# A change to a kernel

A Trainium2 kernel in Tile for eight cores. Each change is traced through the code before it is run; then its result is given, and at the end why.

## The inputs

From the reference program:

~~~python
D_MODEL = 1024
BATCH = 1
SEQ = 1024
DEPTH = 1
MEM_TOKENS = 256
N_MEM_HEADS = 4
DH_MEM = 128
MEM_WIDTH = N_MEM_HEADS * DH_MEM
N_DIFF_HEADS = 8
DH_DIFF = 64
DIFF_Q_WIDTH = N_DIFF_HEADS * 2 * DH_DIFF
DIFF_V_WIDTH = N_DIFF_HEADS * 2 * DH_DIFF
Q_BLOCK = 128
POOL_WINDOWS = (2, 4, 8, 16)
POOL_GROUPS = len(POOL_WINDOWS)
POOL_GROUP_WIDTH = 128
POOL_WIDTH = POOL_GROUPS * POOL_GROUP_WIDTH
N_BRANCHES = 3
IN_COLS = 2 * DIFF_Q_WIDTH + DIFF_V_WIDTH + POOL_WIDTH + MEM_WIDTH + N_BRANCHES * D_MODEL
D_FF = 2816
CONV_WIDTH = 3
NORM_EPS = 1e-6
kernel_name = "hybrid_diffattn_pool_memxattn_convffn"
_drawn_inputs = setup_float32
def setup_float32(seed: int = 0) -> dict:
    key = jax.random.key(0)
    ks = jax.random.split(key, 24)
    def nrm(k, shape, scale):
        return jax.random.normal(k, shape, jnp.float32) * scale
    def gain(k, n):
        return 1.0 + nrm(k, (DEPTH, n), 0.05)
    return {
        "x": nrm(ks[0], (BATCH, SEQ, D_MODEL), 1.0),
        "mem": nrm(ks[1], (BATCH, MEM_TOKENS, D_MODEL), 1.0),
        "norm_mix_pre": gain(ks[2], D_MODEL),
        "w_in": nrm(ks[3], (DEPTH, D_MODEL, IN_COLS), D_MODEL ** -0.5),
        "lambda_q1": nrm(ks[4], (DEPTH, DH_DIFF), 0.1),
        "lambda_k1": nrm(ks[5], (DEPTH, DH_DIFF), 0.1),
        "lambda_q2": nrm(ks[6], (DEPTH, DH_DIFF), 0.1),
        "lambda_k2": nrm(ks[7], (DEPTH, DH_DIFF), 0.1),
        "subln_g": gain(ks[8], 2 * DH_DIFF),
        "w_attn_branch": nrm(ks[9], (DEPTH, DIFF_V_WIDTH, D_MODEL), DIFF_V_WIDTH ** -0.5),
        "pool_w": nrm(ks[10], (DEPTH, POOL_GROUPS, POOL_GROUP_WIDTH, POOL_GROUP_WIDTH), POOL_GROUP_WIDTH ** -0.5),
        "pool_scale": gain(ks[11], POOL_WIDTH),
        "w_pool_branch": nrm(ks[12], (DEPTH, POOL_WIDTH, D_MODEL), POOL_WIDTH ** -0.5),
        "norm_mem": gain(ks[13], D_MODEL),
        "w_mem_kv": nrm(ks[14], (DEPTH, D_MODEL, 2 * MEM_WIDTH), D_MODEL ** -0.5),
        "w_mem_branch": nrm(ks[15], (DEPTH, MEM_WIDTH, D_MODEL), MEM_WIDTH ** -0.5),
        "w_out": nrm(ks[16], (DEPTH, D_MODEL, D_MODEL), D_MODEL ** -0.5),
        "norm_mix_post": gain(ks[17], D_MODEL),
        "norm_ffn_pre": gain(ks[18], D_MODEL),
        "w_up": nrm(ks[19], (DEPTH, D_MODEL, 2 * D_FF), D_MODEL ** -0.5),
        "conv_w": nrm(ks[20], (DEPTH, CONV_WIDTH, 2 * D_FF), CONV_WIDTH ** -0.5),
        "conv_b": nrm(ks[21], (DEPTH, 2 * D_FF), 0.02),
        "w_down": nrm(ks[22], (DEPTH, D_FF, D_MODEL), D_FF ** -0.5),
        "norm_ffn_post": gain(ks[23], D_MODEL),
    }
def setup_float32(seed=0):
    import zlib
    import numpy as np
    out = dict(_drawn_inputs(seed))
    spreads = {}
    factors = {'lambda_k1': 17.188,
     'lambda_q2': 20.771,
     'norm_mem': 8.0,
     'conv_b': 3.316,
     'subln_g': 8.0,
     'pool_scale': 8.0}
    for name, (base, spread) in spreads.items():
        noise = np.random.default_rng([zlib.crc32(name.encode()), seed]).standard_normal(out[name].shape)
        drawn = base * np.exp(spread * noise) if base else spread * noise
        out[name] = __import__('jax').numpy.asarray(drawn.astype(out[name].dtype))
    for name, factor in factors.items():
        out[name] = (out[name] * factor).astype(out[name].dtype)
    return out
def setup_inputs():
    return {k: jnp.asarray(v).astype(jnp.bfloat16) for k, v in setup_float32(0).items()}
~~~

## The kernel

This version passes the check below. Parts that the changes do not touch are left out, as marked.

~~~python
from concourse import bass, mybir
from concourse.kernels.custom_comms.operand import DstId, remote_transfer
from concourse.libnrt import (TRN2_NUM_CORES_PER_NODE, PhysicalAddress, get_dma_mask_from_physical,
                              logical_to_physical_core_id)
from concourse.masks import make_identity
BF = mybir.dt.bfloat16
F32 = mybir.dt.float32
ALU = mybir.AluOpType
ACTF = mybir.ActivationFunctionType
AX = mybir.AxisListType
S, D, EPS = 1024, 1024, 1e-6
KB = D // 128
PAD = 18
WIN = 146
HW = 130
SLOT = 196
DFF = 2816
NEG = -1.0e30
def input_shard_spec():
    mine = (None, ("core_a", "core_b", "hbm"), None)
    return {"x": mine, "mem": mine}
def kernel(tc, ins, outs):
    nc = tc.nc
    pid = nc.partition_id()
    groups = [list(range(8))]
    DEP = mybir.DependencyInfo(mybir.DependencyClass.Sync, mybir.DependencyReason.DATA)
    ORD = mybir.DependencyInfo(mybir.DependencyClass.NoSync, mybir.DependencyReason.DATA)
    def after(b, a, info=DEP):
        tc.add_manual_dep(b.ins, a.ins.name, info, reason="kernel order")
# ... lines 30 to 38 left out
    V, A, G, T, SY = nc.vector, nc.scalar, nc.gpsimd, nc.tensor, nc.sync
    from contextlib import ExitStack
    with ExitStack() as st:
        cst = st.enter_context(tc.tile_pool(name="cst", bufs=1))
        wts = st.enter_context(tc.tile_pool(name="wts", bufs=9))
        sm = st.enter_context(tc.tile_pool(name="sm", bufs=4))
        psg = st.enter_context(tc.tile_pool(name="psg", bufs=2, space=bass.MemoryType.PSUM))
        psf = st.enter_context(tc.tile_pool(name="psf", bufs=1, space=bass.MemoryType.PSUM))
        psh = st.enter_context(tc.tile_pool(name="psh", bufs=1, space=bass.MemoryType.PSUM))
        pss = ExitStack()
        ps_s = pss.enter_context(tc.tile_pool(name="pss", bufs=2, space=bass.MemoryType.PSUM))
        p1 = ExitStack()
        ph1 = p1.enter_context(tc.tile_pool(name="ph1", bufs=1))
        pe = ExitStack()
        xst = pe.enter_context(tc.tile_pool(name="xst", bufs=1))
        wmk = ph1.tile([128, 2, KB, 128], BF, name="wmk")
        wmq = ph1.tile([128, KB, 128], BF, name="wmq")
        hGm = ph1.tile([128, 8, KB, 34], BF, name="hGm")
        memT = ph1.tile([128, KB, 256], BF, name="memT")
        qT = ph1.tile([128, S], BF, name="qT")
        kT = ph1.tile([128, S], BF, name="kT")
        v = ph1.tile([128, 8, 128], BF, name="v")
        bias = ph1.tile([128, 1024], F32, name="bias")
        ob = ph1.tile([128, 8, 128], BF, name="ob")
        kTm = ph1.tile([128, 256], BF, name="kTm")
        vm = ph1.tile([128, 2, 128], BF, name="vm")
        qTm = ph1.tile([128, 512], BF, name="qTm")
        Pm = ph1.tile([128, 4, 256], BF, name="Pm")
        PTm = ph1.tile([128, 2, 512], BF, name="PTm")
        wu_p = ph1.tile([128, KB, 512], BF, name="wu_p")
        hw = ph1.tile([128, KB, WIN], BF, name="hw")
        u = ph1.tile([128, 4, WIN], F32, name="u")
        cnt = ph1.tile([128, 32], F32, name="cnt")
        cnt0 = ph1.tile([128, 32], F32, name="cnt0")
        ic = ph1.tile([128, 4, HW], F32, name="ic")
        ic0 = ph1.tile([128, 4, 32], F32, name="ic0")
        pp = ph1.tile([128, 4, HW], BF, name="pp")
        wsum = [ph1.tile([128, 4, WIN], F32, name=f"ws{g}") for g in range(2)]
        ptm = ph1.tile([128, HW], F32, name="ptm")
        snd = ph1.tile([128, 8, SLOT], BF, name="snd")
        wg = ph1.tile([128, KB, 384], BF, name="wg")
        parts = ((0, 1), (1, 2), (2, 4), (4, 6), (6, 8))
        hG = [ph1.tile([128, 8, b - a, 128], BF, name=f"hG{p}") for p, (a, b) in enumerate(parts)]
        hk = [hG[p][:, :, k - a] for p, (a, b) in enumerate(parts) for k in range(a, b)]
        snd2 = [ph1.tile([128, 8, n, HW], BF, name=f"snd2{n}") for n in (1, 2)]
# ... lines 84 to 86 left out
        xo = xst.tile([128, D], BF, name="xo")
        XC = 624
        SY.dma_start(out=xo[:, 0:XC], in_=x[:, 0:XC])
        A.dma_start(out=xo[:, XC:D], in_=x[:, XC:D])
        xm = xst.tile([32, D], BF, name="xm")
        gcA = [cst.tile([8, 128], BF, name=f"gcA{j}") for j in range(2)]
        A.dma_start(out=gcA[0][:], in_=ins["norm_mix_pre"][0, :].rearrange("(b p) -> b p", p=128))
        warmw = xst.tile([128, 512], BF, name="warmw")
        V.memset(warmw[:], 0.0)
        pw0 = psf.tile([128, 512], F32, name="pw0", tag="f")
        def warm(n, w=512):
            for _ in range(n):
                m = T.matmul(pw0[:, 0:w], lhsT=warmw[:, 0:128], rhs=warmw[:, 0:w], start=True, stop=True)
            return m
        wm0 = warm(5)
        ident = cst.tile([128, 128], BF, name="ident")
        make_identity(nc, ident[:])
        mhalf = cst.tile([128, 1], F32, name="mhalf")
        G.memset(mhalf[:], -0.5)
        i8 = cst.tile([128, 8], F32, name="i8")
        G.iota(i8[:], pattern=[[1, 8]], base=0, channel_multiplier=0, allow_small_or_imprecise_dtypes=True)
        epst = cst.tile([128, 1], F32, name="epst")
        V.memset(epst[:], EPS)
        A.preload_act_table_set("natural_log_exp_and_others")
        wqkv = xst.tile([128, 2, KB, 128], BF, name="wqkv")
        for j in range(2):
            SY.dma_start(out=wqkv[:, j], in_=w_in[:, :, bass.ds(pid * 128 + j * 1024, 128)])
        SY.dma_start(out=xm[:], in_=ins["mem"][0, :, :])
        SY.dma_start(out=gcA[1][:], in_=ins["norm_mem"][0, :].rearrange("(b p) -> b p", p=128))
        def rstd_col(ss, scale, name, eps=EPS):
            if eps is not None:
                a = sm.tile([128, 1], F32, name=name + "_a", tag="rs_a")
                G.tensor_scalar(a[:], ss, scale, eps, op0=ALU.mult, op1=ALU.add)
                ss = a[:]
            b = sm.tile([128, 1], F32, name=name + "_b", tag="rs_b")
            G.tensor_tensor(b[:], ss, mhalf[:], op=ALU.pow)
            return b
        hmask = cst.tile([128, 1], F32, name="hmask")
        V.tensor_scalar(hmask[:], i8[:, bass.ds(pid, 1)], 1.0, None, op0=ALU.min)
        gcp = cst.tile([128, 16], F32, name="gcp")
        tp = psh.tile([128, 1024], BF, name="tpva", tag="h")
# ... lines 128 to 133 left out
        jk = xn = xst.tile([128, D], BF, name="xn")
        ssa = sm.tile([128, 2], F32, name="ssa")
# ... lines 136 to 138 left out
        rsl = sm.tile([128, 1], F32, name="rsl")
        A.activation(rsl[:], ssa[:, 0:1], ACTF.Ln, scale=1.0 / D, bias=ssa[:, 1:2])
        rso = sm.tile([128, 1], F32, name="rso")
        A.activation(rso[:], rsl[:], ACTF.Exp, scale=-0.5)
        dro = xst.tile([128, 128], BF, name="dro")
        V.tensor_scalar(dro[:], ident[:], rso[:], None, op0=ALU.mult)
        tpx = []
        for n, (a, b) in enumerate(((0, 1), (1, 2), (2, 4), (4, 8))):
            t = ps_s.tile([128, 8, 128], F32, name=f"tpx{n}", tag="S") if n < 2 else psg.tile([128, 4, 128], F32, name=f"tpx{n}", tag="g")
# ... lines 148 to 151 left out
        tpm = psh.tile([128, KB, 36], F32, name="tpm", tag="h")
# ... lines 153 to 157 left out
        xTb = cst.tile([128, KB, HW], BF, name="xTb")
        tpo = psf.tile([128, KB, 128], BF, name="tpxo", tag="f")
# ... lines 160 to 165 left out
        hs = [xst.tile([128, b - a, 128], BF, name=f"hs{p}") for p, (a, b) in enumerate(parts)]
        hm_s = xst.tile([128, KB, 34], BF, name="hm_s")
        def own(p):
            a, b = parts[p]
            q = tpx[a][:, 0:b - a]
            if p in (2, 4):
                for k in range(a, b):
                    z = A.activation(hs[p][:, k - a], q[:, k - a], ACTF.Copy, scale=gcp[:, k:k + 1])
            else:
                z = V.tensor_tensor(hs[p][:], q, gx[:, a:b].broadcast_to([128, b - a, 128]), op=ALU.mult)
            return z
# ... lines 177 to 179 left out
        ssm = sm.tile([32, 1], F32, name="ssm")
        jm = xst.tile([32, D], BF, name="jm")
        z = V.tensor_tensor_reduce(jm[:], xm[:], xm[:], 1.0 / D, EPS, op0=ALU.mult, op1=ALU.add, accum_out=ssm[:])
        after(z, last)
        rml = sm.tile([32, 1], F32, name="rml")
        A.activation(rml[:], ssm[:], ACTF.Ln)
        rsm = sm.tile([32, 1], F32, name="rsm")
        z = A.activation(rsm[:], rml[:], ACTF.Exp, scale=-0.5)
        after(A.preload_act_table_set("exp_and_others"), z, ORD)
        drm = xst.tile([32, 32], BF, name="drm")
        V.tensor_scalar(drm[:], ident[0:32, 0:32], rsm[:], None, op0=ALU.mult)
        wv = xst.tile([128, KB, 128], BF, name="wv")
# ... lines 192 to 198 left out
        with tc.collective(replica_groups=groups, shared_outs=[t[:] for t in hG] + [hGm[:]], sems=6) as cc:
            pairs = list(zip(hG + [hGm], hs + [hm_s]))
            def spread(p):
                dst, src = pairs[p]
                cc.remote_dma_broadcast_einops(dst[:].rearrange("p r k t -> p r (k t)"), src[:].rearrange("p k t -> p (k t)"),
                                               remote_sem=cc.sems[p], repeat="R p f -> S p R f")
            for p in range(5):
                spread(p)
            for p in range(5):
                cc.wait_inc(cc.sems[p], 16, acquire=[hG[p][:]])
            spread(5)
            cc.wait_inc(cc.sems[5], 16, acquire=[hGm[:]])
            trig, trig3 = cc.triggers[4], cc.triggers[3]
        for p, (a, b) in enumerate(parts):
# ... lines 213 to 216 left out
        after(SY.dma_start(out=wv[:], in_=w_in[:, :, bass.ds(pid * 128 + 2048, 128)]), trig3)
        bulk = []
        def load(out, in_, first=None, cuts=1, depth=4):
            n = out.shape[1]
            for c in range(cuts):
                a, b = n * c // cuts, n * (c + 1) // cuts
                d = SY.dma_start(out=out[:, a:b], in_=in_[:, a:b])
                if first is not None:
                    after(d, first)
                if len(bulk) >= depth:
                    after(d, bulk[-depth])
                bulk.append(d)
        lamv = cst.tile([128, 4, 64], BF, name="lamv")
# ... lines 230 to 236 left out
        pw = cst.tile([128, 4, 128], BF, name="pw")
        load(pw[:], ins["pool_w"][0, :, :, :].rearrange("g c d -> c g d"))
        gcol = cst.tile([128, 128], BF, name="gcol")
# ... lines 240 to 243 left out
        for nm, src, n in (
            ("subln", ins["subln_g"][0, :], 1),
            ("mix_post", ins["norm_mix_post"][0, :], 8),
            ("ffn_pre", ins["norm_ffn_pre"][0, :], 8),
            ("pool_scale", ins["pool_scale"][0, :], 4),
            ("conv_b", ins["conv_b"][0, :], 44),
# ... lines 250 to 253 left out
        cwr = cst.tile([44, 3, 128], BF, name="cwr")
        after(SY.dma_start(out=cwr[:], in_=ins["conv_w"][0, :, :].rearrange("j (b p) -> b j p", p=128)), trig)
        rcv = cst.tile([128, 8, SLOT], BF, name="rcv")
        rcv2 = cst.tile([128, 24, HW], BF, name="rcv2")
        rcv2v = rcv2[:].rearrange("p (r j) f -> p r j f", r=8)
        slt = cst.tile([128, 8], F32, name="slt")
# ... lines 260 to 262 left out
        sl = cst.tile([128, 1], F32, name="sl")
# ... lines 264 to 272 left out
        ones = cst.tile([128, 128], BF, name="ones")
        z = G.memset(ones[:], 1.0)
        after(z, last)
        pqk = [ps_s.tile([128, 1024], F32, name=f"pqk{j}", tag="S") for j in range(2)]
# ... lines 277 to 290 left out
        for grp in (1, 0):
            ps = psg.tile([128, 4, 128], F32, name=f"psv{grp}", tag="g")
# ... lines 293 to 303 left out
        att = pss.enter_context(tc.tile_pool(name="att", bufs=2, reuse_waits="tile"))
        oss = sm.tile([128, 8], F32, name="oss")
        Pt, Lt, omm, smm, tmx = {}, {}, {}, {}, {}
        def scores(i):
            W = 128 * (i + 1)
            l = sm.tile([128, 2], F32, name=f"l{i}", tag="l")
            Ps, Ss = [], []
            for c in range(2):
                Ss.append(ps_s.tile([128, 1024], F32, name=f"S{i}{c}", tag="S"))
# ... lines 313 to 317 left out
            for c in range(2):
                t = att.tile([128, 1024], F32, name=f"t{i}{c}", tag="t")
                nm = sm.tile([128, 1], F32, name=f"nm{i}{c}", tag="nm")
                tmx[i] = V.tensor_tensor_reduce(t[:, 0:W], Ss[c][:, 0:W], bias[:, 896 - 128 * i:1024], -1.0, 3.0e38,
                                       op0=ALU.add, op1=ALU.min, accum_out=nm[:])
                if i > 1:
                    P = att.tile([128, 1024], BF, name=f"P{i}{c}", tag=f"P{c}", bufs=3)
                else:
                    P = att.tile([128, W], BF, name=f"P{i}{c}", tag=f"p{i}{c}", bufs=1)
# ... lines 327 to 329 left out
        CMB = 4
        out, pat, sqr, cmb, atc = {}, {}, {}, {}, {}
        pair = None
        def total(i, behind=None):
            AT, rc = out[i]
            o = psg.tile([128, 512], F32, name=f"o{i}", tag="g")
            for kb in range(i + 1):
                omm[i] = T.matmul(o[:, 0:128], lhsT=AT[:, kb], rhs=v[:, kb], start=(kb == 0), stop=(kb == i))
                if behind is not None:
                    after(omm[i], behind, ORD)
            if i == 1:
                V.tensor_scalar(ob[:, i], o[:, 0:128], rc[:, 0:1], None, op0=ALU.mult)
            else:
                A.activation(ob[:, i], o[:, 0:128], ACTF.Copy, scale=rc[:, 0:1])
            square(i)
        def values(i):
            nonlocal pair
            Ps, l = Pt[i], Lt[i]
            AT = att.tile([128, 8, 128], BF, name=f"AT{i}", tag="AT") if i > 2 else att.tile([128, i + 1, 128], BF, name=f"AT{i}", tag=f"at{i}", bufs=1)
            rc = sm.tile([128, 2], F32, name=f"rc{i}", tag="rc")
            V.reciprocal(rc[:], l[:])
            if i <= CMB:
                W = 128 * (i + 1)
                c1 = sm.tile([128, 1], F32, name=f"cc{i}", tag="cc")
                V.scalar_tensor_tensor(c1[:], l[:, 0:1], nlam[:], rc[:, 1:2], op0=ALU.mult, op1=ALU.mult)
                cmb[i] = V.scalar_tensor_tensor(Ps[0][:, 0:W], Ps[1][:, 0:W], c1[:], Ps[0][:, 0:W], op0=ALU.mult, op1=ALU.add)
                if i > 1:
                    ps = psg.tile([128, 8, 128], BF, name=f"psat{i}", tag="g")
                else:
                    if i == 1:
                        pair = ps_s.tile([128, 2, 8, 128], BF, name=f"psat{i}", tag="S")
# ... lines 361 to 371 left out
            dg = att.tile([128, 2, 128], BF, name=f"dg{i}", tag="dg")
            V.tensor_scalar(dg[:, 0], ident[:], rc[:, 0:1], None, op0=ALU.mult)
            V.tensor_scalar(dg[:, 1], ident[:], rc[:, 1:2], nlam[:], op0=ALU.mult, op1=ALU.mult)
            for q0 in range(0, i + 1, 4):
                q1 = min(i + 1, q0 + 4)
                ps = psg.tile([128, 4, 128], F32, name=f"psat{i}{q0}", tag="g")
# ... lines 378 to 384 left out
            o = psg.tile([128, 512], F32, name=f"o{i}", tag="g")
# ... lines 386 to 389 left out
        def square(i):
            jk = sm.tile([128, 128], BF, name=f"ajk{i}", tag="ajk", bufs=2)
            sqr[i] = V.tensor_tensor_reduce(jk[:], ob[:, i], ob[:, i], 1.0 / 128, EPS, op0=ALU.mult, op1=ALU.add, accum_out=oss[:, i:i + 1])
        fin, pows, obn = {}, {}, {}
        def finish(a, b):
            n = b - a
            rs = sm.tile([128, 8], F32, name=f"ors{a}")
            pows[a] = G.tensor_tensor(rs[:, a:b], oss[:, a:b], mhalf[:].broadcast_to([128, n]), op=ALU.pow)
            obn[a] = V.tensor_tensor(ob[:, a:b], ob[:, a:b], rs[:, a:b].unsqueeze(2).broadcast_to([128, n, 128]), op=ALU.mult)
            tp = (psh if a == 4 else psg).tile([128, 8, 128], BF, name=f"tpa{a}", tag="h" if a == 4 else "g")
            fin[a] = []
            for i in range(a, b):
                fin[a].append(T.transpose(tp[:, i - a], ob[:, i], ident[:]))
            A.activation(snd[:, a:b, 2:HW], tp[:, 0:n], ACTF.Copy, scale=sub8[:])
            c = min(b, 7)
            V.tensor_copy(snd[:, a + 1:c + 1, 0:2], snd[:, a:c, 128:130])
        gl = {}
        def gate(j, behind=None):
            for hh in range(2):
                pool, tag = (psh, "h") if (j, hh) == (2, 1) else (psf, "f")
                ps = pool.tile([128, 4, 128], F32, name=f"psg{j}{hh}", tag=tag)
# ... lines 411 to 424 left out
        lj = cst.tile([128, 64], F32, name="lj")
        ls = cst.tile([128, 2], F32, name="ls")
# ... lines 427 to 430 left out
        le = cst.tile([128, 2], F32, name="le")
        after(A.activation(le[:], ls[:], ACTF.Exp), qev, ORD)
        nlam = cst.tile([128, 1], F32, name="nlam")
        V.scalar_tensor_tensor(nlam[:], le[:, 1:2], -0.2, le[:, 0:1], op0=ALU.add, op1=ALU.subtract)
        pid128 = sm.tile([128, 1], F32, name="pid128")
# ... lines 436 to 445 left out
        for gp in range(2):
            ps = psf.tile([128, 2, 256], F32, name=f"psu{gp}", tag="f")
# ... lines 448 to 473 left out
        gc = cst.tile([128, 128], F32, name="gc")
        tp = psh.tile([128, 1024], BF, name="tpv", tag="h")
        after(T.transpose(tp[:, 0:128], gcol[:], ident[:]), omm[6], ORD)
        V.tensor_copy(gc[:], tp[:, 0:128])
        def col(nm, b):
            return gc[:, rows[nm] + b:rows[nm] + b + 1]
        def cols(nm, b0, b1, w):
            return gc[:, rows[nm] + b0:rows[nm] + b1].unsqueeze(2).broadcast_to([128, b1 - b0, w])
        sub8 = cst.tile([128, 1], F32, name="sub8")
# ... lines 483 to 487 left out
        pssm = ps_s.tile([128, 4, 256], F32, name="pssm", tag="S")
# ... lines 489 to 493 left out
        ps = psh.tile([128, 2, 256], F32, name="pskm", tag="h")
# ... lines 495 to 504 left out
        ps = psf.tile([128, 512], F32, name="psqm", tag="f")
# ... lines 506 to 508 left out
        nmm = sm.tile([128, 4], F32, name="nmm")
        lm = sm.tile([128, 4], F32, name="lm")
# ... lines 511 to 517 left out
        rlm = sm.tile([128, 4], F32, name="rlm")
# ... lines 519 to 530 left out
        tp = psh.tile([128, 2, 512], BF, name="tppm", tag="h")
        for mt in range(2):
            for tt in range(4):
                z = T.transpose(tp[:, mt, tt * 128:(tt + 1) * 128], Pm[:, tt, mt * 128:(mt + 1) * 128], ident[:])
                after(z, omm[0], ORD)
        ptc = V.tensor_copy(PTm[:], tp[:])
        ps = psh.tile([128, 512], F32, name="psom", tag="h")
        for mt in range(2):
            psom = T.matmul(ps[:], lhsT=vm[:, mt], rhs=PTm[:, mt], start=(mt == 0), stop=(mt == 1))
        pr = ps[:].rearrange("p (r j) -> p r j", r=8)
        A.copy(snd[:, :, 130:194], pr)
        A.copy(snd[:, 1:8, 194:196], pr[:, 0:7, 62:64])
        finish(0, 2)
        gate(1)
# ... lines 545 to 552 left out
        yp = cst.tile([128, 4, HW], BF, name="yp")
        ps = ps_s.tile([128, 4, 256], F32, name="psyp", tag="S")
        for g in range(4):
            after(T.matmul(ps[:, g, 0:HW], lhsT=pw[:, g], rhs=pp[:, g], start=True, stop=True), omm[0], ORD)
        z = V.tensor_tensor(yp[:], ps[:, :, 0:HW], cols("pool_scale", 0, 4, HW), op=ALU.mult)
        after(z, ptc, ORD)
        with tc.collective(replica_groups=groups, shared_outs=[rcv[:], rcv2[:]], sems=3) as cc:
            cc.remote_dma_broadcast_einops(rcv2v[:, :, 0], snd2[0][:, :, 0],
                                           remote_sem=cc.sems[0], rearrange="R p S f -> S p R f")
            cc.remote_dma_broadcast_einops(rcv[:], snd[:], remote_sem=cc.sems[1], rearrange="R p S f -> S p R f")
            cc.remote_dma_broadcast_einops(rcv2v[:, :, 1:3].rearrange("p r j f -> p r (j f)"), snd2[1][:].rearrange("p s j f -> p s (j f)"), remote_sem=cc.sems[2], rearrange="R p S f -> S p R f")
            cc.wait_inc(cc.sems[1], 16, acquire=[rcv[:]])
            cc.wait_inc(cc.sems[0], 16, acquire=[rcv2[:]])
            cc.wait_inc(cc.sems[2], 16, acquire=[rcv2[:]])
            after(cc.triggers[0], pooled, ORD)
            sent = cc.triggers[2]
        pss.close()
        p1.close()
        psi = st.enter_context(tc.tile_pool(name="psi", bufs=4, space=bass.MemoryType.PSUM))
        pha = st.enter_context(tc.tile_pool(name="pha", bufs=1, reuse_waits="tile"))
        wtb = st.enter_context(tc.tile_pool(name="wtb", bufs=7, reuse_waits="tile"))
        ph2 = st.enter_context(tc.tile_pool(name="ph2", bufs=1, reuse_waits="tile"))
        gp = gc[:, rows["mix_post"]:rows["mix_post"] + 8]
        gf = cst.tile([128, KB], F32, name="gf")
        G.tensor_tensor(gf[:], gp, gc[:, rows["ffn_pre"]:rows["ffn_pre"] + 8], op=ALU.mult)
        g2 = cst.tile([128, KB], F32, name="g2")
        G.tensor_tensor(g2[:], gp, gp, op=ALU.mult)
        def wtile(name, shape, early):
            return (wts if early else wtb).tile(shape, BF, name=name, tag="w")
        ab, wo = [], []
        for j in range(2):
            ab.append(wtile(f"ab{j}", [128, KB, 512], True))
            load(ab[j][:], w_ab[:, :, j * 512:(j + 1) * 512], cuts=4)
        pb = wtile("pb", [128, 4, D], True)
        load(pb[:], w_pb, cuts=4)
        mb = wtile("mb", [128, 4, D], True)
        load(mb[:], w_mb, cuts=4)
        gpost = ph2.tile([128, 512], BF, name="gpost")
        for j in range(2):
            wo.append(wtile(f"wo{j}", [128, KB, 512], True))
            load(wo[j][:], w_o[:, :, j * 512:(j + 1) * 512], cuts=4)
        wup = []
        for c in range(11):
            t = wtile(f"wup{c}", [128, KB, 2, 256], c < 3 or c == 10)
            for j in range(2):
                load(t[:, :, j], w_up[:, :, j, c * 256:(c + 1) * 256], first=sent if c >= 4 else None, cuts=2, depth=3 if c in (1, 2, 3) else 4)
            wup.append(t)
        for h in range(2):
            for n in range(2):
                SY.dma_start(out=gpost[h * 64:(h + 1) * 64, n * 256:(n + 1) * 256],
                             in_=ins["norm_ffn_post"][0:1, n * 512 + h * 256:n * 512 + (h + 1) * 256].broadcast_to([64, 256]))
        wdn = []
        for c in range(6):
            nk = min(4, 22 - 4 * c)
            t = wtile(f"wdn{c}", [128, 4, D], True)
            load(t[:, 0:nk], w_dn[:, 4 * c:4 * c + nk, :], cuts=nk)
            wdn.append(t)
        cw = cst.tile([128, 3, 44], F32, name="cw")
        tp2 = psg.tile([128, 3, 64], BF, name="tpc", tag="g")
        for j in range(3):
            after(T.transpose(tp2[:, j, 0:44], cwr[:, j, :], ident[0:44, 0:44]), gl[2, 0][-1], ORD)
        V.tensor_copy(cw[:], tp2[:, :, 0:44])
        tot = sm.tile([128, 2], F32, name="tot")
        G.tensor_scalar(tot[:, 0:1], ssa[:, 1:2], -EPS, float(D), op0=ALU.add, op1=ALU.mult)
        G.tensor_tensor(tot[:, 0:1], tot[:, 0:1], ssa[:, 0:1], op=ALU.add)
        thi = sm.tile([128, 1], BF, name="thi")
        G.tensor_copy(thi[:], tot[:, 0:1])
        G.tensor_tensor(tot[:, 1:2], tot[:, 0:1], thi[:], op=ALU.subtract)
        dtot = pha.tile([128, 2, 128], BF, name="dtot")
        for j in range(2):
            V.tensor_scalar(dtot[:, j], ident[:], tot[:, j:j + 1], None, op0=ALU.mult)
        hsq = pha.tile([128, 2, KB], F32, name="hsq")
        G.tensor_tensor(hsq[:], xTb[:, :, 0:2].rearrange("p k t -> p t k"), xTb[:, :, 0:2].rearrange("p k t -> p t k"), op=ALU.mult)
        hsf = sm.tile([128, 2], F32, name="hsf")
        V.tensor_reduce(hsf[:], hsq[:], axis=AX.X, op=ALU.add)
        hsb = sm.tile([128, 2], BF, name="hsb")
        V.tensor_copy(hsb[:], hsf[:])
        xg = pha.tile([128, KB, HW], BF, name="xg")
        G.tensor_tensor(xg[:], xTb[:], cols("ffn_pre", 0, KB, HW), op=ALU.mult)
        gd = cst.tile([128, KB], F32, name="gd")
        G.tensor_scalar(gd[:], gp, 2.0, None, op0=ALU.mult)
        gw2 = pha.tile([128, KB, 128], BF, name="gw2")
        gws = pha.tile([128, KB, 128], BF, name="gws")
        for k in range(KB):
            A.activation(gw2[:, k], ones[:], ACTF.Copy, scale=gd[:, k:k + 1])
            A.activation(gws[:, k], ones[:], ACTF.Copy, scale=g2[:, k:k + 1])
        om = pha.tile([128, 4, HW], BF, name="om")
        rm = rcv[:].rearrange("p (m h) f -> p m h f", h=2)
# ... lines 641 to 643 left out
        mix = ph2.tile([128, KB, HW], BF, name="mix", tag="mix")
        tgv = rcv2[:].rearrange("p (b d) f -> p d b f", b=3)
        for d in range(KB):
            ps = psi.tile([128, 3, HW], F32, name=f"psb{d}", tag="i")
# ... lines 648 to 655 left out
            m3 = ph2.tile([128, 3, HW], BF, name=f"m3{d}", tag="m3", bufs=3)
            V.scalar_tensor_tensor(m3[:], tgv[:, d], 1.0, ps[:], op0=ALU.add, op1=ALU.mult)
            ma = ph2.tile([128, HW], BF, name=f"ma{d}", tag="ma", bufs=3)
            E = V if d > 4 else G
            E.tensor_tensor(ma[:], m3[:, 0], m3[:, 1], op=ALU.add)
            E.tensor_tensor(mix[:, d], ma[:], m3[:, 2], op=ALU.add)
        yb = ph2.tile([128, KB, HW], BF, name="yb")
        sy = ph2.tile([128, KB, HW], BF, name="sy", tag="sy")
        sxy = ph2.tile([128, KB, HW], BF, name="sxy", tag="sxy")
        s_x = psg.tile([128, HW], F32, name="s_x", tag="g")
        s_y = psg.tile([128, HW], F32, name="s_y", tag="g")
# ... lines 667 to 669 left out
        mx = ph2.tile([128, HW], F32, name="mx")
# ... lines 671 to 673 left out
        s_xy = psh.tile([128, HW], F32, name="s_xy", tag="h")
        s_yy = psf.tile([128, HW], F32, name="s_yy", tag="f")
        yf = [ph2.tile([128, 4, HW], BF, name=f"yf{e}") for e in range(2)]
        runs = ((0, 3), (3, 5), (5, 7), (7, 8))
        po = [psi.tile([128, 3, HW], F32, name=f"pso{d0}", tag="i") for d0, d1 in runs]
        def wout(n, d, k0, k1):
            for k in range(k0, k1):
                T.matmul(po[n][:, d - runs[n][0]], lhsT=wo[d // 4][:, k, (d % 4) * 128:(d % 4 + 1) * 128], rhs=mix[:, k],
                         start=(k == 0), stop=(k == KB - 1))
        def wout_evac(n):
# ... lines 684 to 695 left out
            E = G if d1 < 8 else V
# ... lines 697 to 712 left out
        ups = {}
        def up_mm(blk, ps, j, src, k0, k1, start, stop):
            for k in range(k0, k1):
                mm = T.matmul(ps, lhsT=wup[blk // 2][:, k, j, (blk % 2) * 128:(blk % 2 + 1) * 128], rhs=src(k),
                              start=(start and k == k0), stop=(stop and k == k1 - 1))
                ups.setdefault(blk, []).append(mm)
        early = [psi.tile([128, 2, HW], F32, name=f"psf_{b}", tag="i") for b in range(4)]
        for b in range(4):
            up_mm(b // 2, early[b][:, 0], b % 2, lambda k: xg[:, k], 0, KB, True, False)
        def rsqrt_mean(s, nm):
            lv = ph2.tile([128, HW], F32, name=nm + "l")
            a = A.activation(lv[:], s, ACTF.Ln, scale=1.0 / D, bias=epst[:])
            after(a, table, ORD)
            r = ph2.tile([128, HW], F32, name=nm)
            A.activation(r[:], lv[:], ACTF.Exp, scale=-0.5)
            return r, lv
        r1, l1 = rsqrt_mean(s_y[:], "r1")
        r1h = ph2.tile([128, HW], BF, name="r1h")
        A.activation(r1h[:], l1[:], ACTF.Exp, scale=-0.5)
        r1q = ph2.tile([128, HW], F32, name="r1q")
        A.activation(r1q[:], l1[:], ACTF.Exp, scale=-1.0)
        def bc(r, n):
            return r[:].unsqueeze(1).broadcast_to([128, n, HW])
        q1 = ph2.tile([128, HW], F32, name="q1")
# ... lines 737 to 743 left out
        for e in range(2):
            for b in range(4):
                up_mm(b // 2, early[b][:, 0], b % 2, lambda k: yf[e][:, k - 4 * e], 4 * e, 4 * e + 4, False, e == 1)
        l2 = q1
        A.activation(l2[:], q1[:], ACTF.Ln, scale=1.0 / D, bias=epst[:])
        r2 = ph2.tile([128, HW], BF, name="r2")
        r2i = A.activation(r2[:], l2[:], ACTF.Exp, scale=-0.5)
        table2 = A.preload_act_table_set("gelu_apprx_tanh_and_others")
        after(table2, r2i, ORD)
        h2 = ph2.tile([128, KB, HW], BF, name="h2")
        for e in range(2):
            V.tensor_tensor(h2[:, 4 * e:4 * e + 4], yf[e][:], xg[:, 4 * e:4 * e + 4], op=ALU.add)
        eu = ph2.tile([128, 4, HW], F32, name="eu", tag="mix")
        for e in range(2):
# ... lines 758 to 760 left out
        x1 = ph2.tile([128, KB, HW], F32, name="x1", tag="x1")
        G.tensor_tensor(x1[:], yb[:], gp.unsqueeze(2).broadcast_to([128, KB, HW]), op=ALU.mult)
        G.tensor_tensor(x1[:], x1[:], bc(r1, KB), op=ALU.mult)
        G.tensor_tensor(x1[:], x1[:], xTb[:], op=ALU.add)
        act = ph2.tile([128, 22, 128], BF, name="act")
        for c in range(11):
            for tt in range(2):
# ... lines 768 to 770 left out
                else:
                    pool, tag = (((psi, "i"),) * 4 + ((psf, "f"), (psh, "h")))[(blk - 2) % 6]
                    ps = pool.tile([128, 2, HW], F32, name=f"psf{blk}", tag=tag)
                    pj = [ps[:, j] for j in range(2)]
                    for j in range(2):
                        up_mm(blk, pj[j], j, lambda k: h2[:, k], 0, KB, True, True)
                res = []
                for j in range(2):
                    bi = j * 22 + blk
                    t0 = ph2.tile([128, 128], F32, name=f"c0{blk}{j}", tag=f"c0{j}", bufs=3)
                    z = A.activation(t0[:], pj[j][:, 0:128], ACTF.Identity, scale=cw[:, 0, bi:bi + 1], bias=col("conv_b", bi))
                    after(z, table2, ORD)
                    t1 = ph2.tile([128, 128], F32, name=f"c1{blk}{j}", tag=f"c1{j}", bufs=3)
                    V.scalar_tensor_tensor(t1[:], pj[j][:, 1:129], cw[:, 1, bi:bi + 1], t0[:], op0=ALU.mult, op1=ALU.add)
                    t2 = ph2.tile([128, 128], BF, name=f"c2{blk}{j}", tag=f"c2{j}", bufs=4)
                    V.scalar_tensor_tensor(t2[:], pj[j][:, 2:130], cw[:, 2, bi:bi + 1], t1[:], op0=ALU.mult, op1=ALU.add)
                    res.append(t2)
                ge = ph2.tile([128, 128], BF, name=f"ge{blk}", tag="ge", bufs=3)
                gelu = A.activation(ge[:], res[0][:], ACTF.Gelu_apprx_tanh)
                G.tensor_tensor(act[:, blk], ge[:], res[1][:], op=ALU.mult)
        CHANGE = 17
        def between(batch, b):
            for z in batch:
                for u in ups[b]:
                    after(z, u, ORD)
                for c in range(b + 1, 22):
                    for u in ups[c]:
                        after(u, z, ORD)
        x1b = ph2.tile([128, KB, HW], BF, name="x1b", tag="sy")
        G.tensor_copy(x1b[:, :, 0:128], x1[:, :, 2:HW])
        x1t = ph2.tile([128, 2, 512], BF, name="x1t")
        tp = psg.tile([128, 2, 512], BF, name="tpr", tag="g")
        batch = []
        for t in range(2):
            for k in range(4):
                for h in range(2):
                    batch.append(T.transpose(tp[h * 64:(h + 1) * 64, t, k * 128:(k + 1) * 128], x1b[:, k // 2 * 4 + 2 * h + k % 2, t * 64:(t + 1) * 64], ident[:]))
        between(batch, CHANGE)
        for t in range(2):
            A.copy(x1t[:, t], tp[:, t])
        fold = ph2.tile([128, 2, 64], F32, name="fold")
        for h in range(2):
            G.tensor_tensor(fold[:, h], ident[:, 0:64], ident[:, 64:128], op=ALU.add)
        mine = [ph2.tile([128, 512], BF, name="mine0", tag="sxy"), ph2.tile([128, 512], BF, name="mine1", tag="x1b")]
        ff = pha.tile([128, 2, 512], F32, name="ff")
        pd = [psg.tile([128, 512], F32, name="psd0", tag="g"), psg.tile([128, 512], F32, name="psd1", tag="g"),
              psh.tile([128, 512], F32, name="psd2", tag="h")]
        batch = []
        def down(n, k, t, a, b):
            for h in range(2):
                z = T.matmul(pd[n][h * 64:(h + 1) * 64, 0:b - a], lhsT=act[:, k, t * 64:(t + 1) * 64],
                             rhs=wdn[k // 4][:, k % 4].rearrange("p (n h c) -> p h n c", n=2, h=2)[:, h, a // 256:b // 256], start=(k == 0), stop=(k == 21))
                batch.append(z)
            return z
        table3 = A.preload_act_table_set("natural_log_exp_and_others")
        after(table3, gelu, ORD)
        ss3 = sm.tile([128, 3], F32, name="ss3")
        rf = [sm.tile([128, 1], F32, name=f"rf{t}") for t in range(2)]
        pss3 = [psi.tile([128, 2, HW], F32, name=f"pss3{t}", tag="i") for t in range(2)]
        def square(n, t, a, b, behind=None, start=True, stop=True):
            jk = ph2.tile([128, 512], BF, name=f"fjk{n}", tag="fjk", bufs=1)
            z = A.activation(jk[:, 0:b - a], pd[n][:, 0:b - a], ACTF.Square, scale=1.0 / 32, accum_out=ss3[:, n:n + 1])
            after(z, table3, ORD)
            V.tensor_tensor(ff[:, t, a:b], pd[n][:, 0:b - a], gpost[:, a:b], op=ALU.mult)
            m = T.matmul(pss3[t][:, 0, 0:1], lhsT=fold[:].rearrange("p h q -> p (h q)"), rhs=ss3[:, n:n + 1], start=start, stop=stop)
            if behind is not None:
                after(m, behind, ORD)
            return m
        def scale(t):
            rfl = sm.tile([128, 1], F32, name=f"rfl{t}")
            A.activation(rfl[:], pss3[t][:, 0, 0:1], ACTF.Ln, bias=epst[:])
            A.activation(rf[t][:], rfl[:], ACTF.Exp, scale=-0.5)
            for a in (0, 256):
                V.scalar_tensor_tensor(mine[t][:, a:a + 256], ff[:, t, a:a + 256], rf[t][:], x1t[:, t, a:a + 256], op0=ALU.mult, op1=ALU.add)
        for k in range(22):
            down(0, k, 0, 0, 512)
            if k == 7:
                between(batch, CHANGE)
                batch = []
        lastA = batch[-1]
        for k in range(16):
            for n in (1, 2):
                z = down(n, k, 1, (n - 1) * 256, n * 256)
                if 7 <= k < 12:
                    for u in batch[-2:]:
                        after(u, lastA, ORD)
                if k >= 12:
                    after(z, first, ORD)
            if k == 11:
                first = square(0, 0, 0, 512, z)
                scale(0)
        for n in (1, 2):
            for k in range(16, 22):
                z = down(n, k, 1, (n - 1) * 256, n * 256)
        for z2 in batch:
            after(z2, ups[21][-1], ORD)
            after(z2, ups[21][7], ORD)
        square(1, 1, 0, 256, z, True, False)
        square(2, 1, 256, 512, z, False, True)
        scale(1)
        every = [wtb.tile([64, 8, 512], BF, name=f"every{j}", tag="w") for j in range(4)]
        ov = outs[0][0, :, :].rearrange("(r t p) f -> t p r f", t=2, p=64)
        pieces = tuple((t, n * 256, (n + 1) * 256) for t in range(2) for n in range(2))
        with tc.collective(replica_groups=groups, shared_outs=[e[:] for e in every], sems=5) as cc:
            parcels = ((0, 1, 8), (1, 1, 8), (2, 1, 4), (2, 4, 8), (3, 1, 8))
            for arm in tc.SwitchCoreId([mybir.EngineType.Pool, mybir.EngineType.SP, mybir.EngineType.Activation], n=2 * TRN2_NUM_CORES_PER_NODE):
                me = arm.logical % 8
                to = logical_to_physical_core_id(arm.logical - me, arm.node_id_4 & 1, trn_type="TRN2")
                free = [get_dma_mask_from_physical(logical_to_physical_core_id(arm.logical - me + r, arm.node_id_4 & 1, trn_type="TRN2"), to) for r in range(8)]
                engines = [e for e in range(16) if free[me] >> e & 1]
                masks = [sum(1 << e for e in engines[h::2]) for h in range(2)]
                pa = PhysicalAddress.from_phys(to)
                for j, (t, a, b) in enumerate(pieces if me else ()):
                    cc.remote_dma_fused([remote_transfer(
                        dst_ids=[DstId(rid=pa.rid, pnc=pa.pnc)], dma_engine_mask=masks[h], remote_sem=next(cc.sems[n].sem for n, (c, r0, r1) in enumerate(parcels) if c == j and r0 <= me < r1),
                        src=mine[t][h * 64:(h + 1) * 64, a:b], dst=every[j][:, me, h * 256:(h + 1) * 256]) for h in range(2)])
                if me == 0:
                    cc.wait_entry_barrier(synchronizes=[e[:] for e in every])
                    def own(E, t):
                        for h in range(2):
                            E.dma_start(out=outs[0][0, t * 64:(t + 1) * 64, :].rearrange("p (n h c) -> h p n c", n=2, h=2)[h],
                                        in_=mine[t][h * 64:(h + 1) * 64].rearrange("p (n c) -> p n c", n=2))
                    own(SY, 0)
                    for sem, (j, r0, r1) in enumerate(parcels):
                        cc.wait_inc(cc.sems[sem], sum(m.bit_count() for m in free[r0:r1]), acquire=[every[j][:, r0:r1]])
                        SY.dma_start(out=ov[j // 2][:, r0:r1, j % 2 * 512:(j % 2 + 1) * 512], in_=every[j][:, r0:r1])
                    own(A, 1)
~~~

## The check

Each version is built for the chip and then run in the instruction-level simulator with its race detector on. The run must end, and the outputs must be finite and agree with the reference within bounds. A version can fail by a data race, a semaphore race, a deadlock, NaN or inf, wrong values, a read of memory that it has not written, or a refusal by the build. The simulator fills memory that was never written with NaN and refuses most reads of bytes that still belong to an earlier tile. Tile gives a tile its slot at its first write; tiles of one tag take their slots in the order in which the code first writes them, while other ready work may be reordered; a deadlock over slots is found when the kernel is built.

## Change 1, to the kernel above

~~~diff
--- before.py
+++ after.py
@@ -588,6 +588,9 @@
         mb = wtile("mb", [128, 4, D], True)
         load(mb[:], w_mb, cuts=4)
         gpost = ph2.tile([128, 512], BF, name="gpost")
+        gpost4 = ph2.tile([128, 256], BF, name="gpost4")
+        for q in range(4):
+            SY.dma_start(out=gpost4[q * 32:(q + 1) * 32, :], in_=ins["norm_ffn_post"][0:1, q * 256:(q + 1) * 256].broadcast_to([32, 256]))
         for j in range(2):
             wo.append(wtile(f"wo{j}", [128, KB, 512], True))
             load(wo[j][:], w_o[:, :, j * 512:(j + 1) * 512], cuts=4)
@@ -801,97 +804,117 @@
         x1t = ph2.tile([128, 2, 512], BF, name="x1t")
         tp = psg.tile([128, 2, 512], BF, name="tpr", tag="g")
         batch = []
-        for t in range(2):
-            for k in range(4):
-                for h in range(2):
-                    batch.append(T.transpose(tp[h * 64:(h + 1) * 64, t, k * 128:(k + 1) * 128], x1b[:, k // 2 * 4 + 2 * h + k % 2, t * 64:(t + 1) * 64], ident[:]))
+        for k in range(4):
+            for h in range(2):
+                batch.append(T.transpose(tp[h * 64:(h + 1) * 64, 0, k * 128:(k + 1) * 128], x1b[:, k // 2 * 4 + 2 * h + k % 2, 0:64], ident[:]))
+        for u in range(2):
+            for k in range(2):
+                for q in range(4):
+                    batch.append(T.transpose(tp[q * 32:(q + 1) * 32, 1, (2 * u + k) * 128:(2 * u + k + 1) * 128], x1b[:, 2 * q + k, 64 + u * 32:96 + u * 32], ident[:]))
         between(batch, CHANGE)
         for t in range(2):
             A.copy(x1t[:, t], tp[:, t])
         fold = ph2.tile([128, 2, 64], F32, name="fold")
         for h in range(2):
             G.tensor_tensor(fold[:, h], ident[:, 0:64], ident[:, 64:128], op=ALU.add)
+        fold4 = ph2.tile([128, 4, 32], F32, name="fold4")
+        for q in range(4):
+            G.tensor_tensor(fold4[:, q], fold[:, 0, 0:32], fold[:, 0, 32:64], op=ALU.add)
         mine = [ph2.tile([128, 512], BF, name="mine0", tag="sxy"), ph2.tile([128, 512], BF, name="mine1", tag="x1b")]
         ff = pha.tile([128, 2, 512], F32, name="ff")
         pd = [psg.tile([128, 512], F32, name="psd0", tag="g"), psg.tile([128, 512], F32, name="psd1", tag="g"),
               psh.tile([128, 512], F32, name="psd2", tag="h")]
         batch = []
-        def down(n, k, t, a, b):
-            for h in range(2):
-                z = T.matmul(pd[n][h * 64:(h + 1) * 64, 0:b - a], lhsT=act[:, k, t * 64:(t + 1) * 64],
-                             rhs=wdn[k // 4][:, k % 4].rearrange("p (n h c) -> p h n c", n=2, h=2)[:, h, a // 256:b // 256], start=(k == 0), stop=(k == 21))
+        def down(n, k):
+            for h in range(4 if n else 2):
+                if n:
+                    z = T.matmul(pd[n][h * 32:(h + 1) * 32, 0:256], lhsT=act[:, k, 32 + n * 32:64 + n * 32],
+                                 rhs=wdn[k // 4][:, k % 4, h * 256:(h + 1) * 256], start=(k == 0), stop=(k == 21))
+                else:
+                    z = T.matmul(pd[0][h * 64:(h + 1) * 64, :], lhsT=act[:, k, 0:64],
+                                 rhs=wdn[k // 4][:, k % 4].rearrange("p (n h c) -> p h n c", n=2, h=2)[:, h], start=(k == 0), stop=(k == 21))
                 batch.append(z)
             return z
         table3 = A.preload_act_table_set("natural_log_exp_and_others")
         after(table3, gelu, ORD)
         ss3 = sm.tile([128, 3], F32, name="ss3")
-        rf = [sm.tile([128, 1], F32, name=f"rf{t}") for t in range(2)]
-        pss3 = [psi.tile([128, 2, HW], F32, name=f"pss3{t}", tag="i") for t in range(2)]
-        def square(n, t, a, b, behind=None, start=True, stop=True):
+        rf = [sm.tile([128, 1], F32, name=f"rf{n}") for n in range(3)]
+        pss3 = [psi.tile([128, 2, HW], F32, name=f"pss3{n}", tag="i") for n in range(3)]
+        part = (ff[:, 0], ff[:, 1, 0:256], ff[:, 1, 256:512])
+        res3 = (x1t[:, 0], x1t[:, 1, 0:256], x1t[:, 1, 256:512])
+        done = (mine[0][:], mine[1][:, 0:256], mine[1][:, 256:512])
+        def square(n, behind):
+            w = 256 if n else 512
             jk = ph2.tile([128, 512], BF, name=f"fjk{n}", tag="fjk", bufs=1)
-            z = A.activation(jk[:, 0:b - a], pd[n][:, 0:b - a], ACTF.Square, scale=1.0 / 32, accum_out=ss3[:, n:n + 1])
+            z = A.activation(jk[:, 0:w], pd[n][:, 0:w], ACTF.Square, scale=1.0 / 32, accum_out=ss3[:, n:n + 1])
             after(z, table3, ORD)
-            V.tensor_tensor(ff[:, t, a:b], pd[n][:, 0:b - a], gpost[:, a:b], op=ALU.mult)
-            m = T.matmul(pss3[t][:, 0, 0:1], lhsT=fold[:].rearrange("p h q -> p (h q)"), rhs=ss3[:, n:n + 1], start=start, stop=stop)
-            if behind is not None:
-                after(m, behind, ORD)
+            V.tensor_tensor(part[n], pd[n][:, 0:w], gpost4[:] if n else gpost[:], op=ALU.mult)
+            m = T.matmul(pss3[n][:, 0, 0:1], lhsT=(fold4 if n else fold)[:].rearrange("p h q -> p (h q)"), rhs=ss3[:, n:n + 1], start=True, stop=True)
+            after(m, behind, ORD)
+            rfl = sm.tile([128, 1], F32, name=f"rfl{n}")
+            A.activation(rfl[:], pss3[n][:, 0, 0:1], ACTF.Ln, bias=epst[:])
+            A.activation(rf[n][:], rfl[:], ACTF.Exp, scale=-0.5)
+            for a in range(0, w, 256):
+                V.scalar_tensor_tensor(done[n][:, a:a + 256], part[n][:, a:a + 256], rf[n][:], res3[n][:, a:a + 256], op0=ALU.mult, op1=ALU.add)
             return m
-        def scale(t):
-            rfl = sm.tile([128, 1], F32, name=f"rfl{t}")
-            A.activation(rfl[:], pss3[t][:, 0, 0:1], ACTF.Ln, bias=epst[:])
-            A.activation(rf[t][:], rfl[:], ACTF.Exp, scale=-0.5)
-            for a in (0, 256):
-                V.scalar_tensor_tensor(mine[t][:, a:a + 256], ff[:, t, a:a + 256], rf[t][:], x1t[:, t, a:a + 256], op0=ALU.mult, op1=ALU.add)
         for k in range(22):
-            down(0, k, 0, 0, 512)
+            down(0, k)
             if k == 7:
                 between(batch, CHANGE)
                 batch = []
         lastA = batch[-1]
-        for k in range(16):
-            for n in (1, 2):
-                z = down(n, k, 1, (n - 1) * 256, n * 256)
-                if 7 <= k < 12:
-                    for u in batch[-2:]:
-                        after(u, lastA, ORD)
-                if k >= 12:
-                    after(z, first, ORD)
-            if k == 11:
-                first = square(0, 0, 0, 512, z)
-                scale(0)
-        for n in (1, 2):
-            for k in range(16, 22):
-                z = down(n, k, 1, (n - 1) * 256, n * 256)
+        for k in range(22):
+            z = down(1, k)
+            if k >= 20:
+                for u in batch[-4:]:
+                    after(u, lastA, ORD)
+        lastB = z
+        first = lastB
+        for k in range(22):
+            z = down(2, k)
+            if k >= 5:
+                for u in batch[-4:]:
+                    after(u, first, ORD)
+            if k == 10:
+                first = square(0, z)
+            elif k == 14:
+                first = square(1, z)
         for z2 in batch:
             after(z2, ups[21][-1], ORD)
             after(z2, ups[21][7], ORD)
-        square(1, 1, 0, 256, z, True, False)
-        square(2, 1, 256, 512, z, False, True)
-        scale(1)
-        every = [wtb.tile([64, 8, 512], BF, name=f"every{j}", tag="w") for j in range(4)]
-        ov = outs[0][0, :, :].rearrange("(r t p) f -> t p r f", t=2, p=64)
-        pieces = tuple((t, n * 256, (n + 1) * 256) for t in range(2) for n in range(2))
-        with tc.collective(replica_groups=groups, shared_outs=[e[:] for e in every], sems=5) as cc:
-            parcels = ((0, 1, 8), (1, 1, 8), (2, 1, 4), (2, 4, 8), (3, 1, 8))
+        square(2, z)
+        every = [wtb.tile([64, 8, 512], BF, name=f"every{j}", tag="w") for j in range(2)]
+        every += [wtb.tile([64, 4, D], BF, name=f"every{j}", tag="w") for j in range(2, 4)]
+        lone = wtb.tile([64, D], BF, name="lone", tag="w")
+        for u in range(2):
+            for q in range(4):
+                A.copy(lone[u * 32:u * 32 + 32, q * 256:(q + 1) * 256], done[1 + u][q * 32:(q + 1) * 32])
+        def slot(j, r0, r1):
+            return every[j][:, r0:r1] if j < 2 else every[2 + r0 // 4][32 * j - 64:32 * j - 32, r0 % 4:r0 % 4 + r1 - r0]
+        ov = outs[0][0, :, :].rearrange("(r p) f -> p r f", p=128)
+        with tc.collective(replica_groups=groups, shared_outs=[e[:] for e in every], sems=6) as cc:
+            parcels = ((0, 1, 8), (1, 1, 8), (2, 1, 4), (2, 4, 8), (3, 1, 4), (3, 4, 8))
             for arm in tc.SwitchCoreId([mybir.EngineType.Pool, mybir.EngineType.SP, mybir.EngineType.Activation], n=2 * TRN2_NUM_CORES_PER_NODE):
                 me = arm.logical % 8
                 to = logical_to_physical_core_id(arm.logical - me, arm.node_id_4 & 1, trn_type="TRN2")
                 free = [get_dma_mask_from_physical(logical_to_physical_core_id(arm.logical - me + r, arm.node_id_4 & 1, trn_type="TRN2"), to) for r in range(8)]
                 engines = [e for e in range(16) if free[me] >> e & 1]
-                masks = [sum(1 << e for e in engines[h::2]) for h in range(2)]
                 pa = PhysicalAddress.from_phys(to)
-                for j, (t, a, b) in enumerate(pieces if me else ()):
+                for j in range(4 if me else 0):
+                    n, w = (2, 64) if j < 2 else (4, 32)
+                    src = done[0][:, j * 256:(j + 1) * 256] if j < 2 else done[j - 1]
                     cc.remote_dma_fused([remote_transfer(
-                        dst_ids=[DstId(rid=pa.rid, pnc=pa.pnc)], dma_engine_mask=masks[h], remote_sem=next(cc.sems[n].sem for n, (c, r0, r1) in enumerate(parcels) if c == j and r0 <= me < r1),
-                        src=mine[t][h * 64:(h + 1) * 64, a:b], dst=every[j][:, me, h * 256:(h + 1) * 256]) for h in range(2)])
+                        dst_ids=[DstId(rid=pa.rid, pnc=pa.pnc)], dma_engine_mask=sum(1 << e for e in engines[h::n]),
+                        remote_sem=next(cc.sems[i].sem for i, (c, r0, r1) in enumerate(parcels) if c == j and r0 <= me < r1),
+                        src=src[h * w:(h + 1) * w], dst=slot(j, me, me + 1)[:, 0, h * 256:(h + 1) * 256]) for h in range(n)])
                 if me == 0:
                     cc.wait_entry_barrier(synchronizes=[e[:] for e in every])
-                    def own(E, t):
-                        for h in range(2):
-                            E.dma_start(out=outs[0][0, t * 64:(t + 1) * 64, :].rearrange("p (n h c) -> h p n c", n=2, h=2)[h],
-                                        in_=mine[t][h * 64:(h + 1) * 64].rearrange("p (n c) -> p n c", n=2))
-                    own(SY, 0)
+                    for h in range(2):
+                        SY.dma_start(out=outs[0][0, 0:64, :].rearrange("p (n h c) -> h p n c", n=2, h=2)[h],
+                                     in_=mine[0][h * 64:(h + 1) * 64].rearrange("p (n c) -> p n c", n=2))
+                    for u in range(2):
+                        A.dma_start(out=outs[0][0, 64 + u * 32:96 + u * 32, :], in_=lone[u * 32:u * 32 + 32])
                     for sem, (j, r0, r1) in enumerate(parcels):
-                        cc.wait_inc(cc.sems[sem], sum(m.bit_count() for m in free[r0:r1]), acquire=[every[j][:, r0:r1]])
-                        SY.dma_start(out=ov[j // 2][:, r0:r1, j % 2 * 512:(j % 2 + 1) * 512], in_=every[j][:, r0:r1])
-                    own(A, 1)
+                        cc.wait_inc(cc.sems[sem], sum(m.bit_count() for m in free[r0:r1]), acquire=[slot(j, r0, r1)])
+                        f0, f1, p0, p1 = ((0, 512, 0, 64), (512, 1024, 0, 64), (0, 1024, 64, 96), (0, 1024, 96, 128))[j]
+                        SY.dma_start(out=ov[p0:p1, r0:r1, f0:f1], in_=slot(j, r0, r1))
~~~

### Trace

1. The hunks, in order.
 - `gpost4`: new `ph2` tile [128, 256] BF, loaded by four SP DMAs of 32 partitions.
 - `tpr`: token half t=0 keeps two 64-row pieces. Half t=1 becomes 16 transposes into 32-row quadrants.
 - `fold4`: new F32 tile [128, 4, 32], built from `fold`.
 - `down`: n=1 and n=2 become 32 tokens by four feature quarters, where they were 64 tokens by two 256-column ranges.
 - `rf`, `pss3`: three each. `part`, `res3`, `done` are views. `scale` is merged into `square`.
 - Loop order: all of down 0, all of down 1, then down 2, with `square(0)` at k=10 and `square(1)` at k=14.
 - `every`: two [64, 8, 512] and two [64, 4, D] tiles. New `lone` [64, D], all in `wtb` tag `w`.
 - Collective: six semaphores, four transfers for j≥2, masks `engines[h::n]`, new output DMAs.

2. `gpost4`. The writers are `gpost4[q * 32:(q + 1) * 32, :]` for q=0..3, from `norm_ffn_post[q*256:(q+1)*256]`. All 128 partitions and all 256 columns are filled before the `V.tensor_tensor` in `square`. Can the early SP position block something that it needs itself? `ph2` may take bytes of the closed `ph1`, whose last readers include the second collective's sends. The printed producers of those sends need none of the `wo` or `wup` loads queued after it, so the wait can only delay those loads. It closes without a cycle.

3. Transposes. For u=0, k=0, q=0: out `tp[0:32, 1, 0:128]`, input `x1b[:, 0, 64:96]`, which is [128, 32] and gives [32, 128]. For u=0, k=1, q=2: out `tp[64:96, 1, 128:256]`, block 5, features 640..767. Last, u=1, k=1, q=3: out `tp[96:128, 1, 384:512]`, block 7, tokens 96..127. So partition 32q+p, column 256u+c holds token 64+32u+p, feature 256q+c. `tp` is 2 x 512 x 2 = 2048 bytes, one bank. Does one transpose destroy another's data in that bank? The Trainium skill's PSUM page says that a 2-byte transpose overwrites its own outputs and clears bits, not data; runs of 128 are even and aligned. All 1024 columns in all four quadrants are written before both `A.copy`.

4. `fold4`. `fold[p, 0, r]` is 1 where p%64 == r. `fold[:, 0, 0:32] + fold[:, 0, 32:64]` is 1 where p%32 == r, repeated for q=0..3. As lhsT [128, 128] it gives each output partition m the sum over the partitions equal to m modulo 32: the four quarters of one token. With scale 1/32 squared, that is the mean over 1024 features. `fold` is written earlier on GpSimd and the read stays within the same partitions.

5. `down(n, k)` for n>0. For n=1 lhsT is `act[:, k, 64:96]`; for n=2 it is `act[:, k, 96:128]`. The output is `pd[n][h*32:(h+1)*32, 0:256]`, starting at 0, 32, 64 or 96, with rhs `wdn[k // 4][:, k % 4, h*256:(h+1)*256]`. The last k is 21: `wdn[5]` row 1, which lies in `nk` = 2. Do four open groups in one bank break each other through `start`? Each covers exactly one quadrant, and a first matmul clears bits only over the quadrants it writes, so they are independent. Partition and feature agree with step 3 and with `gpost4`.

6. PE order. `between(batch, CHANGE)` takes down 0 for k=0..7, as before. Down 1 at k=20, 21 is placed after `lastA`. Down 2 at k=5..10 follows `lastB`. At k=10 `square(0, z)` puts its matmul behind down(2,10); k=11..14 follow that matmul. At k=14 `square(1, z)` goes behind down(2,14), and k=15..21 follow it. Is there a loop? The `square(0)` matmul needs the Scalar sum of `pd[0]`, complete at `lastA`, which is ahead through the `lastA` edge on down 1 and the `lastB` edge. The `square(1)` matmul needs only `lastB`. Final edges to `ups[21]` point backwards, to matmuls that do not wait on these down groups. No edge returns.

7. PSUM slots. Tag `g` has two slots; in code order come `tpr`, `psd0`, `psd1`. `psd1` waits for an older tile's last reader, the `A.copy` of `tp` among them, which depends only on the transposes. `psd2` takes tag `h` after the psh blocks (7, 13, 19) are read by their conv steps. `pss3` now needs three of four `psi` slots. Its first write is behind `ups[21]`, so earlier `psf{blk}` tiles need only conv evacuation, which does not wait on the later matmuls. Three live at once is at most four.

8. `square`. `z` writes `ss3[:, n]`; the product is [128, 512] for n=0 and [128, 256] otherwise. `part[1]` is `ff[:, 1, 0:256]`, `part[2]` the other half. `range(0, w, 256)` gives two trips for n=0 and one for n=1, 2, so every column of both `mine` tiles is written. `fjk` has one slot, written only by Scalar in its turn. Only one VectorE tensor input is in PSUM. `rf[n]` is distinct per n.

9. Space. `gpost4` 512 bytes, `fold4` 512, and a few `sm` columns: small growth, and the total cannot be formed from the printed lines. `every` stays 8192 bytes per partition in both shapes, `lone` is 2048; the tag's slots already hold 8 x 2 x 256 x 2 = 8192.

10. `wtb` slots. wup3..wup9 fill seven. Then come five more tiles; `lone` is first written by `A.copy` before the collective touches `every`. That puts slot assignment of `every` after the first copy, hence after `done[1]`. Could this lock? `lone` needs a `wup` slot whose matmuls finish before down 1 ends, and nothing in that chain waits on another core's send in this collective. It is only late.

11. `lone`. For u=1, q=3: `lone[32:64, 768:1024]` from `done[2][96:128]`, both [32, 256], bf16 in SBUF. Are different start partitions allowed on ScalarE? No page forbids it; the Trainium skill's VectorE page models input and output start quadrants as separate values, though that is another engine. All eight starts are multiples of 32. The eight copies fill 64 x 1024 before `A.dma_start` reads `lone`.

12. Transfers. For me=5, j=3: `slot(3, 5, 6)` is `every[3][32:64, 1:2]`, and with `[:, 0, h*256:(h+1)*256]` it is [32, 256], equal to `src[h*32:(h+1)*32]` of `done[2]`. For me=1, j=2: `every[2][0:32, 1:2]`. For j=0, 1: [64, 256] on both sides. me=7, j=2 gives index 3 of 4, in bounds. No two senders share bytes.

13. Semaphores. me=2, j=2 takes semaphore 2; me=4, j=2 takes 3; j=3 takes 4 or 5. Each wait adds `free[r].bit_count()` over its own range. The four slices `engines[h::4]` partition the same engine set, so one piece still gives one increment per engine, if the set has at least four engines. With sixteen, each slice has four engines for 32 rows. The mask function is not printed, so this is the open count.

14. Output. j=2 first part: `slot(2, 1, 4)` is [32, 3, 1024], against `ov[64:96, 1:4, 0:1024]`. j=3 second part: `every[3][32:64, 0:4]`, against `ov[96:128, 4:8]`. Core 0 writes rows 0..63 from `mine[0]` and 64..127 from `lone`. All 1024 rows are covered once, and every acquired region is exactly the one read.

15. Weighing. No certain fault was found. The riskiest new access is the set of four remote pieces into `every[2]` and `every[3]`; it is closed by `acquire=[slot(j, r0, r1)]` with the matching `parcels` range. The remaining doubts are the engine count behind `engines[h::4]`, and the builder's treatment of partial-partition acquires and the later slot assignment. The forecast is a pass.

Verdict before the run: it passes the check (chance of passing: 77 in 100).

### Result

The version passed the check.

## Why change 1 passed

A near version deadlocked:

~~~text
concourse.bass_interp.DeadlockException: Deadlock detected!
Tile every5_2608 (needed by I-2619, InstRemoteDMABroadcastHostgenTriggerAnt from kernel.py::895) is waiting for a slot of tag 'w' of pool 'wtb' (bufs=7); all of that tag's slots are held by every0_2603, every1_2604, every2_2605, every3_2606, every4_2607, lone0_2609, lone1_2610.
If the tiles on a line above must be live at the same time, raise bufs= for their tag or give some of them another tag.
Core 0, ins I-2621, BassTileSwitchBlock from kernel.py::897 deadlocked waiting for instruction I-2619, InstRemoteDMABroadcastHostgenTriggerAnt from kernel.py::895 to complete in instruction I-2621
[cut]
~~~

From that version to this one:

~~~diff
--- before.py
+++ after.py
@@ -885,11 +885,11 @@
         square(2, z)
         every = [wtb.tile([64, 8, 512], BF, name=f"every{j}", tag="w") for j in range(2)]
-        every += [wtb.tile([32, 4, D], BF, name=f"every{j}", tag="w") for j in range(2, 6)]
-        lone = [wtb.tile([32, D], BF, name=f"lone{u}", tag="w") for u in range(2)]
+        every += [wtb.tile([64, 4, D], BF, name=f"every{j}", tag="w") for j in range(2, 4)]
+        lone = wtb.tile([64, D], BF, name="lone", tag="w")
         for u in range(2):
             for q in range(4):
-                A.copy(lone[u][:, q * 256:(q + 1) * 256], done[1 + u][q * 32:(q + 1) * 32])
+                A.copy(lone[u * 32:u * 32 + 32, q * 256:(q + 1) * 256], done[1 + u][q * 32:(q + 1) * 32])
         def slot(j, r0, r1):
-            return every[j][:, r0:r1] if j < 2 else every[2 * j - 2 + r0 // 4][:, r0 % 4:r0 % 4 + r1 - r0]
+            return every[j][:, r0:r1] if j < 2 else every[2 + r0 // 4][32 * j - 64:32 * j - 32, r0 % 4:r0 % 4 + r1 - r0]
         ov = outs[0][0, :, :].rearrange("(r p) f -> p r f", p=128)
         with tc.collective(replica_groups=groups, shared_outs=[e[:] for e in every], sems=6) as cc:
@@ -914,5 +914,5 @@
                                      in_=mine[0][h * 64:(h + 1) * 64].rearrange("p (n c) -> p n c", n=2))
                     for u in range(2):
-                        A.dma_start(out=outs[0][0, 64 + u * 32:96 + u * 32, :], in_=lone[u][:])
+                        A.dma_start(out=outs[0][0, 64 + u * 32:96 + u * 32, :], in_=lone[u * 32:u * 32 + 32])
                     for sem, (j, r0, r1) in enumerate(parcels):
                         cc.wait_inc(cc.sems[sem], sum(m.bit_count() for m in free[r0:r1]), acquire=[slot(j, r0, r1)])
~~~

The easiest place to break was tag `w` of `wtb`, which has `bufs=7`. The wup3..wup9 tiles can leave once their matmuls finish, but the output tiles must coexist. The collective claims every `every` tile through `shared_outs=[e[:] for e in every]`, and `lone` is read only inside the switch arm by `A.dma_start`.

This version asks for two plus two `every` tiles and one `lone`: five live tiles in seven slots. The line that keeps it right is `every += [wtb.tile([64, 4, D], BF, name=f"every{j}", tag="w") for j in range(2, 4)]`, together with the single [64, D] `lone`. It stacks j=2 and j=3 as partitions 0:32 and 32:64 of one tile, and `slot` selects them with `32 * j - 64:32 * j - 32`.

The near version used four [32, 4, D] tiles and two `lone` tiles, so two plus four plus two is eight. Its message shows exactly that: `every0` to `every4`, `lone0` and `lone1` hold all seven, and `every5_2608`, needed by I-2619, waits. The switch I-2621 waits for I-2619, while the only readers that could free `lone0` and `lone1` are inside it.

The deciding rule, one slot per live tile of a tag whatever its partition count, comes from the code's `bufs=7` and the message.

On a chip. No chip run of this version is shown, and a pass in the simulator leaves that open.

The trace in hindsight. Step 10 decided it: it counted seven wup tiles and five new ones and found that nothing in the chain that gives `lone` its slot waits on another core's send in this collective. It did not say outright that the five live together and fit in seven.

Step 6 is false in "matmuls that do not wait on these down groups": `between(batch, CHANGE)` at k == 7 puts `ups[18]` to `ups[21]` after down 0's k=0..7, 16 matmuls. The final `batch` starts at k=8, so there is still no loop.

Steps 2 and 13 leaned on left-out producers and an unprinted mask function; step 11 rested on no page forbidding the partition shift. The pass settles, in the simulator, the masks, the partial acquires and the late slot assignment.

To carry over. When a change splits collective destinations or staging copies into more tiles of one tag, count those that must be live together, including any read only inside the later switch, against `bufs`; a tile with fewer partitions still takes a whole slot.
